# A change to a kernel

A Trainium2 kernel in raw Bass for eight cores. Each change is traced through the code before it is run; then its result is given, and at the end why.

## The inputs

From the reference program:

~~~python
D_MODEL = 1024
BATCH = 1
SEQ = 1024
DEPTH = 1
HEAD_DIM = 64
N_HEADS_A = 8
N_HEADS_B = 8
N_KV_B = 2
GQA_GROUP = N_HEADS_B // N_KV_B
D_A = N_HEADS_A * HEAD_DIM
D_B = N_HEADS_B * HEAD_DIM
D_KV_B = N_KV_B * HEAD_DIM
D_MIX = D_A + D_B
SPLITS = (D_A, 2 * D_A, 3 * D_A, 4 * D_A, 4 * D_A + D_B, 4 * D_A + D_B + D_KV_B, 4 * D_A + D_B + 2 * D_KV_B)
D_IN = 4 * D_A + 2 * D_B + 2 * D_KV_B
DIL_PATTERNS = ((128, 1), (512, 4), (2048, 16))
BLOCK = 128
GRID_W = 64
ROPE_THETA = 10000.0
N_BUCKETS = 32
MAX_DISTANCE = 1024
PLE_DIM = 256
EPS = 1e-6
NEG_INF = -1e30
kernel_name = "hybrid_dilated_gqa2drope_encoder_layer"
_drawn_inputs = setup_inputs
def setup_inputs(seed: int = 0) -> dict:
    key = jax.random.key(seed)
    ks = jax.random.split(key, 13)
    f32 = jnp.float32
    x = jax.random.normal(ks[0], (BATCH, SEQ, D_MODEL), f32)
    p = jax.random.normal(ks[1], (DEPTH, BATCH, SEQ, PLE_DIM), f32)
    ln_g = 1.0 + 0.02 * jax.random.normal(ks[2], (DEPTH, D_MODEL), f32)
    w_in = jax.random.normal(ks[3], (DEPTH, D_MODEL, D_IN), f32) * D_MODEL ** -0.5
    qn_a = 1.0 + 0.02 * jax.random.normal(ks[4], (DEPTH, HEAD_DIM), f32)
    kn_a = 1.0 + 0.02 * jax.random.normal(ks[5], (DEPTH, HEAD_DIM), f32)
    qn_b = 1.0 + 0.02 * jax.random.normal(ks[6], (DEPTH, HEAD_DIM), f32)
    kn_b = 1.0 + 0.02 * jax.random.normal(ks[7], (DEPTH, HEAD_DIM), f32)
    w_out = jax.random.normal(ks[8], (DEPTH, D_MIX, D_MODEL), f32) * D_MIX ** -0.5
    w_ple = jax.random.normal(ks[9], (DEPTH, PLE_DIM, D_MODEL), f32) * PLE_DIM ** -0.5
    w_pgate = jax.random.normal(ks[10], (DEPTH, D_MODEL, D_MODEL), f32) * D_MODEL ** -0.5
    rel_bias = 0.5 * jax.random.normal(ks[11], (N_BUCKETS, N_HEADS_A), f32)
    return {"x": x, "p": p, "ln_g": ln_g, "w_in": w_in, "qn_a": qn_a, "kn_a": kn_a,
            "qn_b": qn_b, "kn_b": kn_b, "w_out": w_out, "w_ple": w_ple,
            "w_pgate": w_pgate, "rel_bias": rel_bias}
def setup_inputs(seed=0):
    import zlib
    import numpy as np
    out = dict(_drawn_inputs(seed))
    spreads = {}
    factors = {'ln_g': 8.0,
     'qn_a': 8.0,
     'kn_a': 8.0,
     'qn_b': 8.0,
     'kn_b': 8.0,
     'rel_bias': 2.916,
     'p': 3.567,
     'w_ple': 3.582,
     'w_pgate': 5.101}
    for name, (base, spread) in spreads.items():
        noise = np.random.default_rng([zlib.crc32(name.encode()), seed]).standard_normal(out[name].shape)
        drawn = base * np.exp(spread * noise) if base else spread * noise
        out[name] = __import__('jax').numpy.asarray(drawn.astype(out[name].dtype))
    for name, factor in factors.items():
        out[name] = (out[name] * factor).astype(out[name].dtype)
    return out
~~~

## The kernel

This version passes the check below. Parts that the changes do not touch are left out, as marked.

~~~python
import math
from contextlib import ExitStack
import concourse.bass as bass
import numpy as np
from concourse import mybir
F32 = mybir.dt.float32
F32R = mybir.dt.float32r
ACT = mybir.ActivationFunctionType
ALU = mybir.AluOpType
AX = mybir.AxisListType
CORES = 8
P = 128
SEQ = 1024
D_MODEL = 1024
KT = D_MODEL // P
MT = SEQ // P
HD = 64
NA = NB = 8
NKV = 2
# ... lines 20 to 26 left out
KEYS_A = 2 * OWN + (RES - 1) * WIN
TILES_A = -(-KEYS_A // P)
# ... lines 29 to 32 left out
EPS = 1e-6
MASKED = 1e30
LAST_M = TILES_A - 1
TILE_ORDER = (LAST_M,) + tuple(range(LAST_M))
assert OWN == P and KEYS_A == 688 and TILES_A == 6 and LAST_A <= HD
# ... lines 38 to 46 left out
SLICES = []
for k in range(KT + 1):
    if k < KT:
        SLICES += [("in", k, KA, 512, TILES_A * (k == KT - 1))]
    if k:
        SLICES += [("in", k - 1, c0, 512, int(k == KT)) for c0 in (QA, QB)]
S_GATES = len(SLICES)
def kvb(k):
    return ("in", k, KVB, 256, MT // 2 * (k == KT - 1))
def gate(k):
    return [("in", k, c0, 512, int(k == KT - 1)) for c0 in (GA, GB)]
STEPS = []
for step in range(KT):
# ... lines 60 to 66 left out
    STEPS += [range(first, len(SLICES))]
S_VA = len(SLICES)
SLICES += [("in", k, VA, 512, TILES_A * (k == KT - 1)) for k in range(KT)]
V_LAST = 3
STEPS += [range(S_VA + k, S_VA + k + 1) for k in range(KT - V_LAST)]
S_OUT = len(SLICES)
# ... lines 73 to 82 left out
assert S_OUT > LO_RING and (LO_RING - HI_RING) % 2 == 0
# ... lines 84 to 87 left out
def in_pair(n):
    return S_OUT - LO_RING + 2 * n + 1 if n < LO_ONLY else S_OUT - RING_PAIRS + n
def lo_cell(s):
    if s < S_OUT:
        return s % LO_RING
    n = (s - S_OUT) % PAIRS
    return in_pair(n) % LO_RING if n < RING_PAIRS else LO_RING + n - RING_PAIRS
def by_pool(s):
    return S_OUT <= s < S_OUT + PAIRS or SLICES[s][0] == "in" and SLICES[s][2] == KVB
EARLY = 10
SPLIT_AT = {1: 10, 2: 11, 3: 12, 4: 13, 5: 14, 6: 15, 7: 16, 9: 17, 10: 18, 11: 19, 12: 20}
assert sorted(SPLIT_AT.values()) == list(range(EARLY, PAIRS))
def split_count(s):
# ... lines 101 to 110 stand in the diff
    with ctx:
        def alloc(stack, name, shape, dt=F32):
            return stack.enter_context(nc.sbuf_tensor(name, shape, dt))
        def sem(name):
            return ctx.enter_context(nc.semaphore(name))
        strip_t = nc.dram_tensor("strip_scratch", (NA, STRIP), F32, kind="Internal")
        ident = alloc(ctx, "ident", [P, P])
        hi_ring = alloc(ctx, "w_high", [P, HI_RING, 512], F32R)
# ... lines 119 to 125 left out
        gates = alloc(ctx, "gates", [P, D_MODEL])
        x_n2 = alloc(ctx, "x_rows2", [P, D_MODEL])
        small = alloc(ctx, "small", [P, 256])
# ... lines 129 to 132 left out
        with ExitStack() as st:
            xnT = alloc(st, "xnT", [P, 2, KT, P], F32R)
            xnew = alloc(st, "xnew", [P, D_MODEL])
            sg = alloc(st, "sg", [P, D_MODEL])
            ofin = alloc(st, "ofin", [P, D_MODEL])
# ... lines 138 to 147 left out
        with ExitStack() as st:
            VB = alloc(st, "VB", [P, MT, NKV, 2 * HD], F32R)
# ... lines 150 to 160 left out
        with ExitStack() as st:
            alloc(st, "raw_0", [P, 8, 512])
            rawKB = alloc(st, "rawKB", [P, MT, NKV, HD])
        with ExitStack() as st:
            alloc(st, "raw_1", [P, 8, 512])
            x_n = [alloc(st, f"x_rows{i}", [P, D_MODEL]) for i in range(2)]
        with ExitStack() as st:
            VAT = alloc(st, "VA", [P, TILES_A, NA, 2 * HD], F32R)
        alloc(ctx, "place4", [P, TILES_A * NA * 2 * HD])
        with ExitStack() as st:
            sq = alloc(st, "sq", [P, 2, 512])
            rope_tmp = alloc(st, "rope_tmp", [P, 2, 512])
# ... lines 173 to 178 left out
        with ExitStack() as st:
            tab_k = alloc(st, "tab_k", [P, 4, MT, HD // 2])
        with ExitStack() as st:
            xo = alloc(st, "x_own", [P, D_MODEL])
        alloc(ctx, "place6", [P, D_MODEL])
        tab_q = alloc(ctx, "tab_q", [P, 4, HD // 2])
        cs = alloc(ctx, "cos_sin", [P, 2, MT, HD // 2])
# ... lines 186 to 189 left out
        with ExitStack() as st:
            yT = alloc(st, "yT", [P, 2, KT, P], F32R)
            PT = alloc(st, "PT", [P, 2, MT, 2, P], F32R)
            U = alloc(st, "U", [P, BIASES, KEYS_A])
            ynat = alloc(st, "ynat", [P, D_MODEL])
# ... lines 195 to 203 left out
        gT = small[:, 0:8]
        msx = small[:, 8:8 + MT + 1]
        eps64 = small[:, 17:17 + MT + 1]
        rstd = small[:, 26:26 + MT + 1]
        ones = small[:, 35:36]
        negmax = small[:, 40:56]
        den = small[:, 56:72]
        rden = small[:, 72:88]
        ss = small[:, 96:160].rearrange("p (i h) -> p i h", h=8)
        ssk = small[:, 160:176].rearrange("p (m h) -> p m h", h=NKV)
        relb = small[0:N_BUCKETS, 176:184]
        ps = ctx.enter_context(nc.psum_tensor("ps", [P, 8, 512], F32))
        gain_in = sem("gain_in")
        ident_in = sem("ident_in")
        warm_set = sem("warm_set")
        bias_in = sem("bias_in")
        tables_in = sem("tables_in")
        x_in = [sem(f"x_in{k}") for k in range(KT)]
        xn_in = [sem(f"xn_in{i}") for i in range(ROW_BUFFERS)]
        xn_sq = sem("xn_sq")
        x_first = [sem(f"x_first{i}") for i in range(2)]
        relb_split, onehot_set = sem("relb_split"), sem("onehot_set")
        x_hi, x_lo = sem("x_hi"), sem("x_lo")
        w_in_s = [sem(f"w_in_s{i}") for i in range(LO_CELLS)]
        w_hi, w_lo_pool, w_lo_dve = sem("w_hi"), sem("w_lo_pool"), sem("w_lo_dve")
        w_used, acc_ready = sem("w_used"), sem("acc_ready")
        strip_mm, strip_add, strip_out = sem("strip_mm"), sem("strip_add"), sem("strip_out")
        u_in = [sem(f"u_in{i}") for i in range(BIASES)]
        dve, pool = sem("dve"), sem("pool")
        ones_set = sem("ones_set")
        stat_sum = sem("stat_sum")
# ... lines 235 to 241 stand in the diff
        va_hi, va_lo = sem("va_hi"), sem("va_lo")
        low_zero, pad_zero, va_zero = sem("low_zero"), sem("pad_zero"), sem("va_zero")
        s_ready, max_done, exp_done = sem("s_ready"), sem("max_done"), sem("exp_done")
        t_ready, pt_hi, pv_done = sem("t_ready"), sem("pt_hi"), sem("pv_done")
        pt_lo = sem("pt_lo")
        ot_out, ot_done, y_ready = sem("ot_out"), sem("ot_done"), sem("y_ready")
        den_inv, gate_div, y_read, y_done = sem("den_inv"), sem("gate_div"), sem("y_read"), sem("y_done")
        yt_ready, yt_hi, yt_lo = sem("yt_ready"), sem("yt_hi"), sem("yt_lo")
        own_in, p_in, p_split = sem("own_in"), sem("p_in"), sem("p_split")
        xn_add, xn_t, xn_hi, xn_lo = sem("xn_add"), sem("xn_t"), sem("xn_hi"), sem("xn_lo")
        gate_ready = sem("gate_ready")
        sig_done, out_calc, out_dma = sem("sig_done"), sem("out_calc"), sem("out_dma")
        weights = {"in": w_in, "out": w_out, "ple": w_ple, "pgate": w_pgate}
        def x_part(part, k, c0, c1):
            return hT[:, k, part * (SEQ + HD) + c0:part * (SEQ + HD) + c1]
        def x_raw(k, c0, c1):
            return hT_in[:, k, SEQ + HD + c0:SEQ + HD + c1]
        def late_place(n):
            return (n >= IN_HT) + (n >= IN_KB) + (n >= IN_VB) - 1
        def high(s):
            n, w = (s - S_OUT) % PAIRS, SLICES[s][3]
            if s < S_OUT:
# ... lines 264 to 269 left out
        def low(s):
            n, w = (s - S_OUT) % PAIRS, SLICES[s][3]
            if s < S_OUT or n < RING_PAIRS:
                return lo_ring[:, lo_cell(s), 0:w]
            return (late_ht, late_kb, late_vb)[late_place(n)][:, n - (IN_HT, IN_KB, IN_VB)[late_place(n)], 1, 0:w]
        def loaded(s):
            n, w = (s - S_OUT) % PAIRS, SLICES[s][3]
            if s < S_OUT or n < RING_PAIRS:
# ... lines 278 to 286 left out
        def high_free(eng, s):
            if HI_RING <= s < S_OUT:
                wait_used(eng, s - HI_RING)
        def low_free(eng, s):
            n = s - S_OUT
# ... lines 292 to 308 left out
        def strip_bank(b):
            return ps[0:NA, 7 - b % 2, :]
        def item_bank(j):
            return ps[:, 7 - j % 2, :]
        def item_rows(i):
            return slice(0, HD if i == LAST_M else P)
        def stat_of(m):
            return slice(MT, MT + 1) if m == LAST_M else slice(m, m + 1)
# ... lines 317 to 323 stand in the diff
            if step < KT - 2:
                return by_act(STEPS[step + 2])
            return range(S_VA + min(2 * (step - KT + 2), step - KT + 4),
                         S_VA + min(2 * (step - KT + 3), step - KT + 5, KT))
        ROWS = [slice(0, HD), slice(HD, P)]
        def item_highs(j):
            i, bank = ITEM_ORDER[j], item_bank(j)
            if i < TILES_A:
                n = P if i != TILES_A - 1 else LAST_A
# ... lines 333 to 339 left out
        def item_lows(j):
            i = ITEM_ORDER[j]
            if i < TILES_A:
# ... lines 343 to 356 left out
        def tiles_of(u):
            return TILES_A if u >= NB else MT
# ... lines 359 to 367 left out
        def s_banks(u):
            b = 6 if u % 2 == 0 else 0
            return ps[:, b:b + 2, :].rearrange("p b n -> p (b n)")
        def t_tiles(u, b):
            return range(4 * b, min(4 * b + 4, tiles_of(u)))
        def pt_place(u, b, part):
            n = len(t_tiles(u, b))
            return (ps[:, 2 + b, 0:n * P].rearrange("p (t q) -> p t q", q=P), PT[:, u % 2, 4 * b:4 * b + n, part, :])
        OT_BANK = ps[:, 4, 0:2 * P]
        Y_BANK = ps[:, 5, :].rearrange("p (i d) -> p i d", d=2 * HD)
        def y_cols(g):
            c0 = D_MODEL // 2 + 256 * g if g < 2 else 256 * (g - 2)
            return slice(c0, c0 + 256)
# ... lines 381 to 383 left out
        def yt_place(n, part):
            blocks = YT_PARTS[n][0]
            bank = ps[:, YT_BANKS[n], :].rearrange("p (j n) -> p j n", n=P)
            return bank[:, blocks[0] % 4:blocks[0] % 4 + len(blocks)], yT[:, part, blocks[0]:blocks[-1] + 1, :]
        PARTS = ((0, 0, 512, 6), (1, 0, 256, 7), (1, 256, 512, 0))
        def gate_bank(n):
            _, c0, c1, bank = PARTS[n]
            return ps[:, bank, 0:c1 - c0]
        def out_cols(n):
            c, c0, c1, _ = PARTS[n]
            return slice(512 * c + c0, 512 * c + c1)
        block = ctx.enter_context(nc.Block())
        @block.sync
        def _(sp):
            def load_slice(s):
                w, k, c0, n, _ = SLICES[s]
                low_free(sp, s)
                sp.dma_start(loaded(s), weights[w][0, k * P:(k + 1) * P, c0:c0 + n])\
                    .then_inc(w_in_s[lo_cell(s)], 16)
# ... lines 403 to 405 left out
            for s in range(S_GATES):
                _, k, c0, _, _ = SLICES[s]
                if s == 0:
                    for c in range(2):
                        sp.dma_start(x_raw(0, 512 * c, 512 * c + 512), xT[0:P, 512 * c:512 * c + 512])\
                            .then_inc(x_first[c], 16)
                        if c == 0:
                            load_slice(0)
                    continue
# ... lines 415 to 425 stand in the diff
            for s in range(S_OUT + 2, S_OUT + 8):
                load_slice(s)
            sp.wait_ge(kb_norm, 1)
            sp.dma_start(xo[:, :], x_rows[0:P, :]).then_inc(own_in, 16)
            def load_bias(h):
                if h >= BIASES:
                    sp.wait_ge(max_done, NB + h - BIASES + 1)
# ... lines 433 to 439 left out
            for s in range(S_OUT + 8, S_OUT + IN_KB):
                load_slice(s)
# ... lines 442 to 445 left out
            for s in range(S_OUT + IN_KB, S_OUT + IN_VB):
                load_slice(s)
            load_bias(BIASES)
            for s in range(S_OUT + IN_VB, S_OUT + PAIRS):
                load_slice(s)
            for h in range(BIASES + 1, NA):
                load_bias(h)
            for s in range(S_OUT + PAIRS, NS):
                load_slice(s)
# ... lines 455 to 459 left out
        def _(gp):
            n = [0]
            def link(ins):
                n[0] += 1
                ins.then_inc(pool, 1)
                gp.wait_ge(pool, n[0])
            gp.memset(msx, 1.0)
            gp.memset(ones, 1.0).then_inc(ones_set, 1)
            def zero_pad(j):
                if j < 2:
                    gp.wait_ge(t_ready, 2 * (NB - 2 + j) + 2)
                gp.memset(probs[:, j * PAD_A + KEYS_A:(j + 1) * PAD_A], 0.0).then_inc(pad_zero, 1)
            def split_slice(s):
                slice_in(gp, s)
                high_free(gp, s)
                link(gp.tensor_copy(high(s), loaded(s)))
                gp.tensor_tensor(low(s), loaded(s), high(s).bitcast(F32), ALU.subtract).then_inc(w_lo_pool, 1)
            def ot_add(u):
                gp.wait_ge(ot_out, u + 1)
                if u >= 2:
                    gp.wait_ge(y_ready, u - 1)
                gp.tensor_tensor(OTs[:, u % 2, :], OTc[:, u % 2, 0:P], OTc[:, u % 2, P:], ALU.add)\
                    .then_inc(ot_done, 1)
# ... lines 483 to 489 stand in the diff
                gp.wait_ge(y_read, g + 1)
                gp.wait_ge(gate_div, g + 1)
                gp.tensor_tensor(ynat[:, y_cols(g)], ysum[:, g % 2, :], gates[:, y_cols(g)], ALU.mult)\
                    .then_inc(y_done, 1)
            def split_p():
                gp.wait_ge(p_in, 16)
                link(gp.tensor_copy(pTr[:, 0], pTs[:, :, :]))
                gp.tensor_tensor(pTr[:, 1], pTs[:, :, :], pTr[:, 0].bitcast(F32), ALU.subtract).then_inc(p_split, 1)
            for s in range(S_GATES, S_VA):
                if s == STEPS[2].stop:
                    gp.wait_ge(bias_in, 48)
                    gp.tensor_copy(onehot[:, :], onehot_in[:, :]).then_inc(onehot_set, 1)
                if by_pool(s):
                    split_slice(s)
            gp.wait_ge(kb_norm, 1)
            for s in range(S_OUT, S_OUT + EARLY):
                split_slice(s)
            for u in range(UNITS):
# ... lines 508 to 519 left out
                if u in SPLIT_AT:
                    split_slice(S_OUT + SPLIT_AT[u])
# ... lines 522 to 526 left out
        def _(act):
            act.dma_start(gT, ln_g).then_inc(gain_in, 16)
            def hi_slice(s):
                slice_in(act, s)
                high_free(act, s)
                act.activation(high(s), loaded(s), ACT.Copy).then_inc(w_hi, 1)
            def load_rows(m):
                if m >= ROW_BUFFERS:
                    act.wait_ge(xn_sq, m - ROW_BUFFERS + 1)
                act.dma_start(xn[m % ROW_BUFFERS][:, :], x_rows[m * P:(m + 1) * P, :])\
                    .then_inc(xn_in[m % ROW_BUFFERS], 16)
            def square_rows(m):
                act.wait_ge(xn_in[m % ROW_BUFFERS], 16 * (m // ROW_BUFFERS + 1))
# ... lines 540 to 546 stand in the diff
                if s == 0:
                    for c in range(2):
                        c0, c1 = 512 * c, 512 * c + 512
                        act.wait_ge(x_first[c], 16)
                        act.activation(x_part(0, 0, c0, c1), x_raw(0, c0, c1), ACT.Copy, scale=gT[:, 0:1])\
                            .then_inc(x_hi, 1)
                        if c == 0:
                            hi_slice(0)
                    continue
                if col == KA:
# ... lines 557 to 571 stand in the diff
                if j >= 2:
                    act.wait_ge(item_red, j - 1)
                rows = item_rows(i)
                act.activation(sq[rows, j % 2, :], raw[rows, i, :], ACT.Square).then_inc(item_sq, 1)
            def item_rooted(j):
# ... lines 577 to 583 stand in the diff
                act.wait_ge(item_t, j + 1)
                if j == 8:
                    act.wait_ge(strip_out, 16)
                for src, dst in item_highs(j):
                    ins = act.activation(dst, src, ACT.Copy)
                ins.then_inc(item_hi, 1)
            item_squares(0)
            item_squares(1)
            def kv_out():
                for b in range(MT // 2):
                    act.wait_ge(acc_ready, ACC2 + b + 1)
                    kv = ps[:, b, :].rearrange("p (t c) -> p t c", t=2)
                    act.activation(rawKB[:, 2 * b:2 * b + 2, :, :].rearrange("p t h d -> p t (h d)"),
                                   kv[:, :, 0:NKV * HD], ACT.Copy).then_inc(kb_raw, 1)
                    for t in range(2):
                        m = 2 * b + t
                        act.activation(VB[:, m, :, 0:HD],
                                       kv[:, t, NKV * HD:].rearrange("p (h d) -> p h d", d=HD),
                                       ACT.Copy, scale=rstd[:, m:m + 1]).then_inc(vb_hi, 1)
# ... lines 603 to 622 stand in the diff
                if item_sum_at(step + 1) is not None and 0 < step < KT - 1:
# ... lines 624 to 639 stand in the diff
                rows, src = slice(0, P), ps[:, m, :]
                if m == LAST_M:
                    act.activation(va_end[:, :], ps[HD:, m, :], ACT.Copy).then_inc(va_end_out, 1)
                    act.wait_ge(va_end_sum, 1)
                    rows, src = slice(0, HD), va_end[:, :]
                act.activation(VAT[rows, m, :, 0:HD], src.rearrange("p (h d) -> p h d", d=HD), ACT.Copy,
                               scale=rstd[rows, stat_of(m)]).then_inc(va_hi, 1)
            def exp(u):
# ... lines 648 to 655 left out
            def pt_high(u, b):
# ... lines 657 to 660 left out
                act.activation(dst, src, ACT.Copy).then_inc(pt_hi, 1)
            def ot_copy(u):
# ... lines 663 to 665 left out
                act.activation(OTc[:, u % 2, :], OT_BANK, ACT.Copy).then_inc(ot_out, 1)
            def yt_high(n):
                act.wait_ge(yt_ready, n + 1)
                src, dst = yt_place(n, 0)
                act.activation(dst, src, ACT.Copy).then_inc(yt_hi, 1)
            for m in range(TILES_A):
                if m == 2:
                    exp(0)
                if m == TILES_A - 1:
# ... lines 675 to 690 left out
            for q in range(PAIRS, LATE):
                if q == PAIRS + 3:
                    yt_high(2)
                hi_slice(S_OUT + q)
            for c in range(2):
                act.wait_ge(xn_t, c + 1)
                act.activation(xnT[:, 0, 4 * c:4 * c + 4, :], ps[:, 2 + c, :].rearrange("p (j n) -> p j n", n=P),
                               ACT.Copy).then_inc(xn_hi, 1)
            for q in range(LATE, NS - S_OUT):
                hi_slice(S_OUT + q)
# ... lines 701 to 704 left out
        def _(dv):
            n = [0]
            def link(ins):
                n[0] += 1
                ins.then_inc(dve, 1)
                dv.wait_ge(dve, n[0])
            def lo_slice(s):
                dv.wait_ge(w_hi, split_count(s))
                dv.tensor_tensor(low(s), loaded(s), high(s).bitcast(F32), ALU.subtract).then_inc(w_lo_dve, 1)
            dv.memset(gates[:, 0:512], 0.0).then_inc(warm_set, 1)
# ... lines 715 to 717 left out
            def tables():
                dv.wait_ge(tables_in, 32)
                dv.scalar_tensor_tensor(out=gains[:, 4], in0=gains[:, 0], scalar=-float(HD) ** 0.5,
                                        in1=gains[:, 1], op0=ALU.mult, op1=ALU.mult)
                link(dv.tensor_scalar(gains[:, 2], gains[:, 2], -float(HD) ** 0.5, None, ALU.mult))
                for t, (tab, odd) in enumerate(((0, 0), (1, 1), (1, 0), (0, 1))):
                    dv.tensor_tensor(tab_q[:, t], cs[:, tab, 0], gains[:, 2, odd::2], ALU.mult)
                    ins = dv.tensor_tensor(tab_k[:, t], cs[:, tab],
                                           gains[:, 3, odd::2].unsqueeze(1).broadcast_to([P, MT, HD // 2]),
                                           ALU.mult)
                link(ins)
            def bias_table():
                dv.wait_ge(bias_in, 48)
# ... lines 731 to 736 stand in the diff
                for c in range(col == KA and (2 if k == 0 else 1)):
                    c0, c1 = (512 * c, 512 * c + 512) if k == 0 else (0, SEQ)
                    dv.wait_ge(x_hi, k + 1 + (c if k == 0 else 1))
                    def x_low(dst, c0, c1):
                        return dv.scalar_tensor_tensor(out=dst, in0=x_raw(k, c0, c1), scalar=gT[:, k:k + 1],
                                                       in1=x_part(0, k, c0, c1).bitcast(F32),
                                                       op0=ALU.mult, op1=ALU.subtract)
                    if c1 == SEQ:
                        link(x_low(hT[:, k, SEQ:SEQ + HD], SEQ - HD, SEQ))
                    x_low(x_part(1, k, c0, c1), c0, c1).then_inc(x_lo, 1)
                    if k == 0 and c == 0:
# ... lines 748 to 757 stand in the diff
                    dv.tensor_tensor(raw[0:HD, m, :], ps[0:HD, m, :], raw[0:HD, m, :], ALU.add).then_inc(raw_dve, 1)
                elif m < 7:
                    dv.tensor_copy(raw[:, m, :], ps[:, m, :]).then_inc(raw_dve, 1)
                else:
                    dv.tensor_copy(raw[:, m, :].rearrange("p (j g d) -> p g j d", g=NKV, d=HD),
                                   ps[:, m, :].rearrange("p (g j d) -> p g j d", g=NKV, d=HD)).then_inc(raw_dve, 1)
            def rope(x1, x2, tab, tmp1, tmp2):
                dv.tensor_tensor(tmp1, x2, tab(1), ALU.mult)
                dv.tensor_tensor(tmp2, x1, tab(2), ALU.mult)
                link(dv.tensor_tensor(x1, x1, tab(0), ALU.mult))
                link(dv.tensor_tensor(x2, x2, tab(3), ALU.mult))
                dv.tensor_tensor(x1, x1, tmp1, ALU.subtract)
                return dv.tensor_tensor(x2, x2, tmp2, ALU.add)
            def item_sums(j):
                i = ITEM_ORDER[j]
                dv.wait_ge(item_sq, j + 1)
                rows = item_rows(i)
                dv.tensor_reduce(ss[rows, i, :], sq[rows, j % 2, :].rearrange("p (h d) -> p h d", d=HD), AX.X, ALU.add)\
                    .then_inc(item_red, 1)
            def item_normed(j):
                i = ITEM_ORDER[j]
# ... lines 779 to 781 left out
                link(dv.reciprocal(norms, norms))
                r = raw[rows, i, :].rearrange("p (h d) -> p h d", d=HD)
                ins = dv.tensor_tensor(r, r, norms.unsqueeze(2).broadcast_to([norms.shape[0], 8, HD]), ALU.mult)
                if i == 6:
                    link(ins)
                    ins = dv.tensor_tensor(r, r, gains[:, 4].unsqueeze(1).broadcast_to([P, 8, HD]), ALU.mult)
                if i == 7:
                    link(ins)
                    tmp = rope_tmp[:, :, 0:256].rearrange("p t (h d) -> p t h d", d=HD // 2)
# ... lines 791 to 793 left out
                ins.then_inc(item_norm, 1)
            def item_low(j):
                dv.wait_ge(item_hi, j + 1)
                for src, high, dst in item_lows(j):
                    ins = dv.tensor_tensor(dst, src, high.bitcast(F32), ALU.subtract)
                ins.then_inc(item_lo, 1)
            def strip_sum(b):
                n0, n1 = 512 * b, min(512 * b + 512, STRIP)
# ... lines 802 to 813 stand in the diff
                    src = ps[:, m // 2, :].rearrange("p (t g h d) -> p t g h d", t=2, g=2, d=HD)[:, m % 2, 1]
# ... lines 815 to 830 stand in the diff
                                      .broadcast_to([P, MT * NKV, HD]), ALU.mult))
                tmp = rope_tmp[:, :, :].rearrange("p t (m h d) -> p t m h d", h=NKV, d=HD // 2)
                rope(rawKB[:, :, :, 0::2], rawKB[:, :, :, 1::2],
# ... lines 834 to 869 stand in the diff
                m = TILE_ORDER[i]
                rows, src = slice(0, P), ps[:, m, :]
                if m == LAST_M:
                    dv.wait_ge(va_end_out, 1)
                    dv.tensor_tensor(va_end[:, :], ps[0:HD, m, :], va_end[:, :], ALU.add).then_inc(va_end_sum, 1)
                    rows, src = slice(0, HD), va_end[:, :]
                dv.wait_ge(va_hi, i + 1)
                dv.scalar_tensor_tensor(out=VAT[rows, m, :, HD:], in0=src.rearrange("p (h d) -> p h d", d=HD),
                                        scalar=rstd[rows, stat_of(m)], in1=VAT[rows, m, :, 0:HD].bitcast(F32),
                                        op0=ALU.mult, op1=ALU.subtract).then_inc(va_lo, 1)
            def largest(u):
# ... lines 881 to 889 left out
                dv.tensor_tensor_reduce(out=probs_of(u), in0=s_banks(u)[:, 0:KEYS_A], in1=bias,
                                        scale=1.0, scalar=3e38, op0=ALU.add, op1=ALU.min,
# ... lines 892 to 899 left out
            def y_sums(g):
# ... lines 901 to 903 left out
                dv.tensor_reduce(ysum[:, g % 2, :].rearrange("p (i d) -> p i d", d=HD),
                                 Y_BANK.rearrange("p i (part d) -> p i d part", part=2), AX.X, ALU.add)\
# ... lines 906 to 910 left out
            for m in range(TILES_A):
                if m == 1:
                    largest(0)
                if m == 2:
                    dv.wait_ge(item_t, N_ITEMS)
                    dv.memset(VAT[HD:, LAST_M].bitcast(F32), 0.0).then_inc(va_zero, 1)
                if m == 3:
                    largest(1)
                if m == TILES_A - 1:
# ... lines 920 to 936 left out
            def add_x(c):
# ... lines 938 to 941 left out
                dv.tensor_tensor(xnew[:, cols], ps[:, OUT_BANKS[c], :], xo[:, cols], ALU.add).then_inc(xn_add, 1)
# ... lines 943 to 957 left out
            for i, (c, c0, c1, _) in enumerate(PARTS):
# ... lines 959 to 961 left out
                dv.tensor_tensor(ofin[:, cols], sg[:, cols], xnew[:, cols], ALU.add).then_inc(out_calc, 1)
        @block.tensor
        def _(pe):
# ... lines 965 to 972 left out
            def project(s, tiles, bank0, used=True):
                _, k, _, w, done = SLICES[s]
                rhs = [high(s), low(s)]
                for m in tiles:
                    if w == 512:
                        dst, first, signal = ps[:, bank0 + m, :], k == 0, bool(done)
                    else:
                        dst = ps[:, m // 2, w * (m % 2):w * (m % 2) + w]
# ... lines 981 to 983 left out
                    if w == 512 and m == LAST_M:
# ... lines 985 to 992 left out
            def bank_free(s, b):
                if s < S_GATES:
# ... lines 995 to 999 left out
                else:
                    pe.wait_ge(gate_done, b - 3)
            pe.wait_ge(warm_set, 1)
            for _ in range(WARM_UP):
                pe.matmul(ps[:, 0, 0:WARM_COLS], gates[:, 0:P], gates[:, 0:WARM_COLS], start=True, stop=True)
            def first_slice(k):
                w_parts = [high(k), low(k)]
                for part_x, part_w in ((0, 0), (1, 0), (0, 1)):
                    for m in range(TILES_A):
# ... lines 1009 to 1015 left out
                        if m < LAST_M:
                            pe.matmul(ps[:, m, :], x_part(part_x, k, m * P, (m + 1) * P), w_parts[part_w],
                                      start=k + part_x + part_w == 0, stop=False)
                product_last(ps[:, LAST_M, :], k, w_parts, k == 0, False)\
                    .then_inc(w_used, 1)
            for s in range(S_GATES):
                _, k, c0, _, _ = SLICES[s]
# ... lines 1023 to 1025 left out
                if c0 == KA:
                    pe.wait_ge(x_lo, k + 2)
                wait_split(pe, s)
                project(s, range(TILES_A) if c0 == KA else (0,), {KA: 0, QA: 6, QB: 7}[c0])
            def strip(b):
                n0, n1 = 512 * b, min(512 * b + 512, STRIP)
                dst = strip_bank(b)[:, 0:n1 - n0]
                if b == 0:
                    pe.wait_ge(bias_in, 48)
                    pe.wait_ge(relb_split, 1)
                    pe.wait_ge(onehot_set, 1)
                    pe.wait_ge(raw_dve, 4)
# ... lines 1038 to 1044 stand in the diff
                if j < 8:
# ... lines 1046 to 1057 stand in the diff
                    else:
                        src = rawKB[:, 4 * (i - 8) + t, :, :].rearrange("p h d -> p (h d)")
                    n = src.shape[0]
                    ins = pe.transpose(item_bank(j)[:, t * P:t * P + n], src, ident[0:n, 0:n])
                ins.then_inc(item_t, 1)
            def scores(u):
                dilated, h, g, pair = unit(u)
                if u == 0:
                    pe.wait_ge(item_lo, N_ITEMS)
# ... lines 1067 to 1071 left out
                for c0 in (0, 512):
                    c1 = min(c0 + 512, keys_of(u))
                    dst = s_banks(u)[:, c0:c1]
                    high, low = (QAH, QAL) if dilated else (QBH, QBL)
                    keys = KTA[:, g, pair, c0:c1] if dilated else KTB[:, g, c0:c1]
# ... lines 1077 to 1080 left out
            for step in range(2 * KT):
                if item_at(step) is not None:
                    transpose_item(item_at(step))
                for s in STEPS[step] if step < len(STEPS) else ():
                    c0 = SLICES[s][2]
                    wait_split(pe, s)
                    project(s, range({KVB: MT, VA: TILES_A}.get(c0, 1)), {GA: 4, GB: 5}.get(c0, 0))
                    if s == STEPS[step][0] and step in STRIP_STEPS:
                        strip(STRIP_STEPS[step])
            def transpose_probs(u):
# ... lines 1091 to 1093 left out
                for b in range(2):
# ... lines 1095 to 1098 left out
                    for kt in t_tiles(u, b):
                        ins = pe.transpose(ps[:, 2 + b, (kt % 4) * P:(kt % 4 + 1) * P],
                                           padded_of(u)[:, kt * P:(kt + 1) * P], ident[:, :])
                    ins.then_inc(t_ready, 1)
            def values(u):
                dilated, h, _, _ = unit(u)
                pe.wait_ge(pt_lo, 2 * u + 2)
                if u == 0:
                    pe.wait_ge(va_lo, TILES_A)
# ... lines 1108 to 1279 left out
~~~

## The check

Each version is built for the chip and then run in the instruction-level simulator with its race detector on. The run must end, and the outputs must be finite and agree with the reference within bounds. A version can fail by a data race, a semaphore race, a deadlock, NaN or inf, wrong values, a read of memory that it has not written, or a refusal by the build. The simulator fills memory that was never written with NaN and refuses most reads of bytes that still belong to an earlier tile.

## Change 1, to the kernel above

~~~diff
--- before.py
+++ after.py
@@ -101,10 +101,11 @@
     return sum(by_pool(q) == by_pool(s) for q in range(s + 1))
 ITEM_ORDER = (0, 6, 7, 1, 2, 3, 4, 5, 8, 9)
 SUM_STEP = (0, 1, 2, 4, 5, 6, 7, 8)
-STRIP_STEPS = {1: 0, 2: 1, 5: 2}
-ROW_BUFFERS = 3
-SQUARES = {0: (0,), 1: (1, 2), 2: (3,), 3: (4,), 4: (5,), 5: (6, 7)}
-STATS = {1: (0, 1), 4: (1, 4), 5: (4, MT + 1)}
+STRIP_STEPS = {1: 0, 2: 1, 4: 2}
+ITEM_STEPS = (2, 3, 5, 6, 7, 8, 9, 10, 13, 14)
+ROW_BUFFERS, EARLY_ROWS = 3, 5
+SQUARES = {0: 5, 1: 6, 2: 7}
+STATS_STEP = 3
 def hybrid_layer(nc, xT, x_rows, pT, ln_g, w_in, w_out, w_ple, w_pgate, rel_bias,
                  gains_c, ident_c, onehot_c, mask_c, cs_c, out):
     ctx = ExitStack()
@@ -235,7 +236,8 @@
         x_root, rstd_ready = sem("x_root"), sem("rstd_ready")
         raw_act, raw_dve = sem("raw_act"), sem("raw_dve")
         item_sq, item_red, item_root, item_norm = sem("item_sq"), sem("item_red"), sem("item_root"), sem("item_norm")
-        kb_sum, kb_root, kb_norm = sem("kb_sum"), sem("kb_root"), sem("kb_norm")
+        kb_sq, kb_sum, kb_root, kb_norm = sem("kb_sq"), sem("kb_sum"), sem("kb_root"), sem("kb_norm")
+        gate_silu = sem("gate_silu")
         item_t, item_hi, item_lo = sem("item_t"), sem("item_hi"), sem("item_lo")
         kb_raw, vb_hi, vb_lo, gate_done = sem("kb_raw"), sem("vb_hi"), sem("vb_lo"), sem("gate_done")
         va_end_out, va_end_sum = sem("va_end_out"), sem("va_end_sum")
@@ -317,7 +319,7 @@
         def item_sum_at(step):
             return SUM_STEP.index(step) if step in SUM_STEP else None
         def item_at(step):
-            return item_sum_at(step - 2) if step - 2 in SUM_STEP else {13: 8, 14: 9}.get(step)
+            return ITEM_STEPS.index(step) if step in ITEM_STEPS else None
         def by_act(slices):
             return [s for s in slices if not by_pool(s)]
         def slices_of(step):
@@ -415,11 +417,9 @@
                 if c0 == KA:
                     sp.dma_start(x_raw(k, 0, SEQ), xT[k * P:(k + 1) * P, :]).then_inc(x_in[k], 16)
                 load_slice(s)
-            for s in range(S_GATES, STEPS[1].stop):
-                load_slice(s)
             for dst, src, arrived in constants:
                 sp.dma_start(dst, src).then_inc(arrived, 16)
-            for s in range(STEPS[1].stop, S_OUT + 2):
+            for s in range(S_GATES, S_OUT + 2):
                 load_slice(s)
             sp.wait_ge(strip_add, 3)
             sp.dma_start(strip_t.ap(), strip_s[:, :]).then_inc(strip_out, 16)
@@ -483,7 +483,7 @@
             def divide_gate(g):
                 gt = gates[:, y_cols(g)].rearrange("p (i d) -> p i d", d=HD)
                 gp.wait_ge(den_inv, g + 1)
-                gp.wait_ge(gate_done, 2)
+                gp.wait_ge(gate_silu, 1)
                 gp.tensor_tensor(gt, gt, rden[:, 4 * g:4 * g + 4].unsqueeze(2).broadcast_to([P, 4, HD]), ALU.mult)\
                     .then_inc(gate_div, 1)
             def gate_heads(g):
@@ -540,7 +540,7 @@
                 rows = xn[m % ROW_BUFFERS][:, :]
                 act.activation(rows, rows, ACT.Square, accum_out=msx[:, m:m + 1]).then_inc(xn_sq, 1)
             act.wait_ge(ones_set, 1)
-            act.activation(small[:, 36:37], ones, ACT.Copy)
+            act.activation(small[:, 36:37], ones, ACT.Sqrt)
             act.wait_ge(gain_in, 16)
             for s in range(S_GATES):
                 _, k, col, _, _ = SLICES[s]
@@ -557,15 +557,27 @@
                     act.wait_ge(x_in[k], 16)
                     act.activation(x_part(0, k, 0, SEQ), x_raw(k, 0, SEQ), ACT.Copy, scale=gT[:, k:k + 1])\
                         .then_inc(x_hi, 1)
+                if s == S_GATES - 2:
+                    for m in range(ROW_BUFFERS):
+                        load_rows(m)
                 hi_slice(s)
-            for step in range(2):
-                for s in by_act(STEPS[step]):
-                    hi_slice(s)
-            for m in range(ROW_BUFFERS):
-                load_rows(m)
-            for m in range(0, 8, 2):
+            def raw_out(m):
                 act.wait_ge(acc_ready, ACC1 + m + 1)
                 act.activation(raw[:, m, :], ps[:, m, :], ACT.Copy).then_inc(raw_act, 1)
+            gate0, gate1 = by_act(STEPS[1])
+            for m in range(ROW_BUFFERS):
+                square_rows(m)
+            for m in range(ROW_BUFFERS, 2 * ROW_BUFFERS):
+                load_rows(m)
+            hi_slice(gate0)
+            for m in range(ROW_BUFFERS, EARLY_ROWS):
+                square_rows(m)
+            for m in range(2 * ROW_BUFFERS, MT):
+                load_rows(m)
+            for m in range(0, 6, 2):
+                raw_out(m)
+            hi_slice(gate1)
+            raw_out(6)
             def item_squares(j):
                 i = ITEM_ORDER[j]
                 act.wait_ge(raw_dve if i % 2 else raw_act, i // 2 + 1)
@@ -577,7 +589,7 @@
                 i = ITEM_ORDER[j]
                 rows = item_rows(i)
                 act.wait_ge(item_red, j + 1)
-                act.wait_ge(stat_sum, 3 if 4 <= i < TILES_A else 2 if 1 <= i < 4 else 1)
+                act.wait_ge(stat_sum, 2 if i == LAST_M else 1)
                 act.activation(ss[rows, i, :], ss[rows, i, :], ACT.Sqrt,
                                bias=eps64[rows, stat_of(i if i < TILES_A else 0)]).then_inc(item_root, 1)
             def item_high(j):
@@ -603,20 +615,25 @@
             def gates_out():
                 for c in range(2):
                     act.wait_ge(acc_ready, ACC2 + 5 + c)
-                    act.activation(gates[:, 512 * c:512 * c + 512], ps[:, 4 + c, :], ACT.Silu,
+                    act.activation(gates[:, 512 * c:512 * c + 512], ps[:, 4 + c, :], ACT.Copy,
                                    scale=rstd[:, 0:1]).then_inc(gate_done, 1)
+            def kb_square():
+                act.wait_ge(kb_raw, MT // 2)
+                act.wait_ge(item_norm, ITEM_ORDER.index(7) + 1)
+                act.activation(rope_tmp[:, :, :].rearrange("p t n -> p (t n)"),
+                               rawKB[:, :, :, :].rearrange("p m h d -> p (m h d)"), ACT.Square).then_inc(kb_sq, 1)
             for step in range(2 * KT):
-                if step < KT and item_sum_at(step - 1) is not None:
+                if step < KT and item_sum_at(step - 1) is not None and step < KT - 1:
                     item_rooted(item_sum_at(step - 1))
-                if step == 6:
-                    act.wait_ge(stat_sum, 3)
+                if step == STATS_STEP + 1:
+                    act.wait_ge(stat_sum, 2)
                     act.activation(rstd, msx, ACT.Sqrt).then_inc(x_root, 1)
                 if step == KT - 1:
                     act.wait_ge(rstd_ready, 1)
-                    item_squares(7)
                     kv_out()
                     item_rooted(6)
-                if step == KT - 1:
+                    item_high(item_at(step))
+                    item_squares(7)
                     gates_out()
                 if step == KT:
                     item_rooted(7)
@@ -624,16 +641,18 @@
                     item_squares(item_sum_at(step + 1))
                 for s in slices_of(step):
                     hi_slice(s)
-                if item_at(step) is not None:
+                if item_at(step) is not None and step != KT - 1:
                     item_high(item_at(step))
-                for m in SQUARES.get(step, ()):
-                    square_rows(m)
-                for m in SQUARES.get(step, ()):
-                    if m + ROW_BUFFERS < MT:
-                        load_rows(m + ROW_BUFFERS)
+                if step in SQUARES:
+                    square_rows(SQUARES[step])
+                if step == KT:
+                    kb_square()
                 if step == KT + 1:
                     act.wait_ge(kb_sum, 1)
                     act.activation(ssk, ssk, ACT.Sqrt).then_inc(kb_root, 1)
+                if step == KT + 4:
+                    act.wait_ge(gate_done, 2)
+                    act.activation(gates[:, :], gates[:, :], ACT.Silu).then_inc(gate_silu, 1)
             def va_high(i):
                 m = TILE_ORDER[i]
                 act.wait_ge(acc_ready, ACC3 + i + 1)
@@ -731,6 +750,12 @@
                 link(dv.tensor_copy(relb_r[0:N_BUCKETS], relb))
                 dv.tensor_tensor(relb_r[N_BUCKETS:], relb, relb_r[0:N_BUCKETS].bitcast(F32), ALU.subtract)\
                     .then_inc(relb_split, 1)
+            def row_stats(c0, c1):
+                dv.wait_ge(xn_sq, min(c1, MT))
+                if c1 > MT:
+                    link(dv.tensor_copy(msx[0:HD, MT:], msx[P - HD:, MT - 1:MT]))
+                link(dv.tensor_scalar(msx[:, c0:c1], msx[:, c0:c1], 1.0 / D_MODEL, EPS, ALU.mult, ALU.add))
+                dv.tensor_scalar(eps64[:, c0:c1], msx[:, c0:c1], HD * EPS, None, ALU.mult).then_inc(stat_sum, 1)
             dv.wait_ge(gain_in, 16)
             for s in range(S_GATES):
                 _, k, col, _, _ = SLICES[s]
@@ -748,10 +773,14 @@
                         lo_slice(0)
                 if s:
                     lo_slice(s)
-            for step in range(2):
-                for s in by_act(STEPS[step]):
-                    lo_slice(s)
+            bias_table()
+            tables()
+            gate0, gate1 = by_act(STEPS[1])
+            lo_slice(gate0)
             for m in range(1, 8, 2):
+                if m == 7:
+                    row_stats(0, EARLY_ROWS)
+                    lo_slice(gate1)
                 dv.wait_ge(acc_ready, ACC1 + m + 1)
                 if m == LAST_M:
                     link(dv.tensor_copy(raw[0:HD, m, :], ps[HD:, m, :]))
@@ -802,12 +831,6 @@
                 dv.wait_ge(strip_mm, b + 1)
                 dv.tensor_tensor(strip_s[:, n0:n1], strip_bank(b)[:, 0:n1 - n0], strip_s[:, n0:n1], ALU.add)\
                     .then_inc(strip_add, 1)
-            def row_stats(c0, c1):
-                dv.wait_ge(xn_sq, min(c1, MT))
-                if c1 > MT:
-                    link(dv.tensor_copy(msx[0:HD, MT:], msx[P - HD:, MT - 1:MT]))
-                link(dv.tensor_scalar(msx[:, c0:c1], msx[:, c0:c1], 1.0 / D_MODEL, EPS, ALU.mult, ALU.add))
-                dv.tensor_scalar(eps64[:, c0:c1], msx[:, c0:c1], HD * EPS, None, ALU.mult).then_inc(stat_sum, 1)
             def vb_low():
                 for m in range(MT):
                     dv.wait_ge(vb_hi, 2 * (m // 2) + 2)
@@ -815,16 +838,14 @@
                     dv.scalar_tensor_tensor(out=VB[:, m, :, HD:], in0=src, scalar=rstd[:, m:m + 1],
                                             in1=VB[:, m, :, 0:HD].bitcast(F32), op0=ALU.mult,
                                             op1=ALU.subtract).then_inc(vb_lo, 1)
-            def dense_keys():
-                dv.wait_ge(kb_raw, MT // 2)
-                dv.wait_ge(dve, n[0])
-                dv.wait_ge(item_norm, 8)
-                kb = rawKB[:, :, :, :].rearrange("p m h d -> p (m h) d")
+            def dense_key_sums():
+                dv.wait_ge(kb_sq, 1)
                 kb2 = rope_tmp[:, :, :].rearrange("p t n -> p (t n)").rearrange("p (i d) -> p i d", d=HD)
-                link(dv.tensor_tensor(kb2, kb, kb, ALU.mult))
                 link(dv.tensor_reduce(ssk.rearrange("p m h -> p (m h)"), kb2, AX.X, ALU.add))
                 dv.tensor_tensor(ssk, ssk, eps64[:, 0:MT].unsqueeze(2).broadcast_to([P, MT, NKV]), ALU.add)\
                     .then_inc(kb_sum, 1)
+            def dense_keys():
+                kb = rawKB[:, :, :, :].rearrange("p m h d -> p (m h) d")
                 dv.wait_ge(kb_root, 1)
                 link(dv.reciprocal(ssk, ssk))
                 link(dv.tensor_tensor(kb, kb, ssk.rearrange("p m h -> p (m h)").unsqueeze(2)
@@ -834,36 +855,31 @@
                      lambda t: tab_k[:, t].unsqueeze(2).broadcast_to([P, MT, NKV, HD // 2]),
                      tmp[:, 0], tmp[:, 1]).then_inc(kb_norm, 1)
             for step in range(2 * KT):
-                if step in STATS and step == 1:
-                    row_stats(*STATS[step])
-                if step < KT and item_sum_at(step - 1) is not None:
+                if step < KT - 1 and item_sum_at(step - 1) is not None:
                     item_normed(item_sum_at(step - 1))
                 if step == KT:
                     item_normed(7)
-                if item_sum_at(step) is not None and step < KT:
+                if item_sum_at(step) is not None and step < KT - 1:
                     item_sums(item_sum_at(step))
-                if step == 6:
+                if step == STATS_STEP:
+                    row_stats(EARLY_ROWS, MT + 1)
+                if step == STATS_STEP + 2:
                     dv.wait_ge(x_root, 1)
                     dv.reciprocal(rstd, rstd).then_inc(rstd_ready, 1)
                     dv.wait_ge(rstd_ready, 1)
                 if step in STRIP_STEPS:
                     strip_sum(STRIP_STEPS[step])
-                if step != KT - 1:
-                    for s in slices_of(step):
-                        lo_slice(s)
-                if step in STATS and step > 1:
-                    row_stats(*STATS[step])
-                if step == 0:
-                    bias_table()
-                    tables()
                 if step == KT - 1:
                     vb_low()
                     item_normed(6)
-                    for s in slices_of(step):
-                        lo_slice(s)
+                    item_low(item_at(step))
                     item_sums(7)
-                if item_at(step) is not None:
+                for s in slices_of(step):
+                    lo_slice(s)
+                if item_at(step) is not None and step != KT - 1:
                     item_low(item_at(step))
+                if step == KT:
+                    dense_key_sums()
                 if step == KT + 1:
                     dense_keys()
             def va_low(i):
@@ -1038,7 +1054,7 @@
                 elif b == 1:
                     pe.wait_ge(raw_act, 4)
                 else:
-                    pe.wait_ge(item_lo, 3)
+                    pe.wait_ge(item_lo, 1)
                 pe.matmul(dst, relb_r[:, :], onehot[:, n0:n1], start=True, stop=True).then_inc(strip_mm, 1)
             def transpose_item(j):
                 i = ITEM_ORDER[j]
@@ -1046,12 +1062,10 @@
                     pe.wait_ge(item_norm, j + 1)
                 else:
                     pe.wait_ge(kb_norm, 1)
-                if j < 2:
+                if j < 3:
                     pe.wait_ge(strip_add, j + 1)
-                else:
+                if j >= 2:
                     pe.wait_ge(item_lo, j - 1)
-                if j == 4:
-                    pe.wait_ge(strip_add, 3)
                 for t in range(4):
                     if i < 8:
                         src = raw[item_rows(i), i, t * P:(t + 1) * P]
~~~

### Trace

1. Hunks in order.
- Constants: strip 2 moves from step 5 to 4. `ITEM_STEPS` is new, `SQUARES` holds one row per step, `STATS` becomes `STATS_STEP = 3`. `SUM_STEP` is a context line and stays `(0, 1, 2, 4, 5, 6, 7, 8)`.
- Semaphores `kb_sq` and `gate_silu` are added.
- `item_at` now reads `ITEM_STEPS`.
- Sync: constants are issued before the slices from `S_GATES`.
- Pool: `divide_gate` waits on `gate_silu`.
- ACT prologue: Sqrt warm-up; row loads, squares, raw copies and two gate slices are reordered.
- `item_rooted`: new `stat_sum` thresholds.
- ACT step loop: `gates_out` copies, Silu comes later over `gates`; `kb_square` writes `rope_tmp`; step 7 is rebuilt.
- DVE: `row_stats` moves up, the prologue is reordered, `dense_keys` is split, the step loop is rebuilt.
- PE: strip 2 waits `item_lo` 1; `transpose_item` waits are regrouped.

2. Does strip 2 at step 4 collide in PSUM? `strip_bank(2)` is bank 7, `strip_bank(1)` is bank 6. Item 0 used bank 7 at step 2. The wait `item_lo, 1` comes after `item_low(0)`, which itself waits `item_hi` 1, so both readers of bank 7 are done. Item 2 uses bank 7 at step 5 and waits `strip_add, j + 1` = 3. Item 1 in bank 6 waits `strip_add` 2. These close on `pe.wait_ge(strip_add, j + 1)`.

3. Row buffers. ACT issues loads 0 to 2 during the prologue and squares 0, 1, 2. `load_rows(3..5)` wait `xn_sq` 1, 2, 3, already produced by earlier ACT instructions. Squares 3 and 4 bring `xn_sq` to 5; loads 6 and 7 wait 4 and 5. Squares 5, 6, 7 run at steps 0, 1, 2. Each reload waits for completion of the square of the buffer's previous tenant, so the in-place square is not overwritten early.

4. Statistics. `row_stats(0, 5)` waits `xn_sq` 5 and touches columns 0 to 4; ACT's accumulator later writes columns 5 to 7. The second call, DVE step 3, waits `xn_sq` 8 and covers columns 5 to 8. ACT's Sqrt of all `msx` at step 4 waits `stat_sum` 2. Item i = 5 (`LAST_M`) needs column 8 and waits 2; the others use columns 0 to 4, covered by 1. Closed by those counts.

5. Gate change. `gates_out` writes with Copy and increments `gate_done` twice. At step 12 ACT waits `gate_done` 2, applies Silu in place and increments `gate_silu`. Pool reads only after `gate_silu` 1. The same-engine read is held by the semaphore wait.

6. `kb_square`: `rawKB` has 8·2·64 = 1024 elements per partition and `rope_tmp` 2·512 = 1024. It waits `kb_raw` 4 and `item_norm` 3, since `ITEM_ORDER.index(7)` = 2, so item i = 7 has finished with `rope_tmp`. `dense_key_sums` waits `kb_sq`; the later rope's writes come after its linked reduction. No overlap remains.

7. The ACT prologue's raw copies and the DVE prologue's raw copies cover m = 0, 2, 4, 6 and 1, 3, 5, 7 still. `gate0, gate1 = by_act(STEPS[1])` needs exactly two slices, and removal of the `STEPS[0]` loop needs none there; the lines that build these steps are left out, so this is not settled. `hi_slice(gate1)` follows ACT's m = 4 copy and `lo_slice(gate1)` precedes DVE's m = 7; no ACT wait in between depends on DVE's m = 7.

8. DVE step loop by hand, KT = 8. `item_sum_at` gives step 0→0, 1→1, 2→2, 4→3, 5→4, 6→5, 7→6, 8→7.
- `if item_sum_at(step) is not None and step < KT - 1: item_sums(...)`: steps 0, 1, 2, 4, 5, 6 give sums 0 to 5.
- `if step < KT - 1 and item_sum_at(step - 1) is not None: item_normed(...)`: steps 1, 2, 3, 5, 6 give normed 0 to 4.
- At step 7 both guards are false. The old guards were `step < KT`, which gave `item_normed(5)` and `item_sums(6)` there.
- The step 7 block contains `vb_low()`, `item_normed(6)`, `item_low(item_at(step))`, `item_sums(7)`; step 8 has `item_normed(7)`.
Is `item_sums(6)` called anywhere else? The whole DVE loop stands in the diff, and only `item_sums(7)` is explicit. So `item_sums(6)` and `item_normed(5)` have been dropped.

9. ACT side. Rooted by the loop: the guard `and step < KT - 1` gives steps 1, 2, 3, 5, 6, items 0 to 4. At step 7 `item_rooted(5)` is excluded and the block runs `act.wait_ge(rstd_ready, 1)`, `kv_out()`, `item_rooted(6)`. Item 6's squares were issued at step 6, so `item_sq` is not the obstacle. `item_rooted(6)` begins with `act.wait_ge(item_red, j + 1)`, that is `item_red` ≥ 7.

10. What is `item_red` then? `item_sums` is printed in full and increments it once per call. Six calls, 0 to 5, make 6. The seventh possible call is `item_sums(7)`, behind `item_normed(6)` and `item_low(4)` on the DVE queue. Could DVE reach it? `vb_low` is satisfied by `kv_out`. Part of `item_normed` (its wait on the root) is left out, but the next call settles it alone: `item_at(7)` is `ITEM_STEPS.index(7)` = 4, and `item_low(4)` does `dv.wait_ge(item_hi, 5)`. ACT has issued `item_high` for items 0 to 3 at steps 2, 3, 5, 6, so `item_hi` is at most 4. `item_high(4)` stands after `item_rooted(6)` in ACT's step 7 block. Moreover, `item_sums(7)` waits `item_sq` 8, from `item_squares(7)`, which also stands after `item_rooted(6)`.

11. Thus ACT waits for `item_red` 7, whose only remaining increment lies behind DVE waits that only later ACT instructions meet. The Trainium skill's pages on the engines describe both queues as strict FIFO, so neither can step past its wait. PE also needs `item_norm` for item 5 at step 8 and does not supply these counts.

12. Weighing: steps 2 to 6 found ordered accesses, and step 7 leaves only the unseen slice lists. Steps 8 to 11 give a cycle that holds on every schedule, caused by step 7 losing `item_sums(6)`, `item_rooted(5)` and `item_normed(5)`. The forecast is a deadlock between the Scalar and Vector engines at step 7.

Verdict before the run: it deadlocks (chance of passing: 3 in 100).

### Result

The version deadlocked.

~~~text
DeadlockException: Deadlock detected!
simulate(): machine quiescent with 17 timeline(s) still parked — deadlock:
  core 0 I-1246: parked on SemWait { wait: SyncWait { sync_type: semaphore, id: 171, ant_name: Some("item_root"), wait_mode: sem_ge_imm, wait_value: Some(7), wait_reg: None }, receive_overhead_ns: 7 }
  core 0 I-175: parked on SemWait { wait: SyncWait { sync_type: semaphore, id: 151, ant_name: Some("w_used"), wait_mode: sem_ge_imm, wait_value: Some(43), wait_reg: None }, receive_overhead_ns: 0 }
  core 0 I-2053: parked on SemWait { wait: SyncWait { sync_type: semaphore, id: 172, ant_name: Some("item_norm"), wait_mode: sem_ge_imm, wait_value: Some(6), wait_reg: None }, receive_overhead_ns: 12 }
[cut]
~~~

## Trying a fix

Steps 8 to 11 found this fault. The DVE line parks on item_root 7 in item_normed(6), the PE line on item_norm 6; the ACT line is cut. SUM_STEP must place sums 0 to 6 before step 7 and keep item 7 outside the guards, mending all three lost calls.

~~~diff
--- before.py
+++ after.py
@@ -101,5 +101,5 @@
     return sum(by_pool(q) == by_pool(s) for q in range(s + 1))
 ITEM_ORDER = (0, 6, 7, 1, 2, 3, 4, 5, 8, 9)
-SUM_STEP = (0, 1, 2, 4, 5, 6, 7, 8)
+SUM_STEP = (0, 1, 2, 3, 4, 5, 6, 8)
 STRIP_STEPS = {1: 0, 2: 1, 4: 2}
 ITEM_STEPS = (2, 3, 5, 6, 7, 8, 9, 10, 13, 14)
~~~

Sums 0 to 6 now run at steps 0 to 6, roots and norms 0 to 5 at steps 1 to 6, and step 7 supplies item 6. Each square comes one step before its sum, and item 7 is squared only once, since entry 8 lies beyond the guards. Items 3 to 6 run earlier, but their raw copies and first statistics are ready. A later fault in the Silu or dense-key lines may still be hidden. Chance of passing: 84 in 100.

The patched version passed the check.

The run confirms that the one changed line completes the sequence for all eight items, on the simulator only, since the patched version was not run on a chip. It cures the fault. It keeps the change's guards but places the squares and sums of items 3 to 6, and the roots and normalizations of items 3 to 5, one step earlier than the old table did; the root and normalization of item 6 stay at step 7. "SUM_STEP must" is too strong: widening the three guards to `step < KT` is another place to mend. "Each square comes one step before its sum" fails for item 1, squared before the loop, and for item 7, squared and summed at step 7.

## Why change 1 failed

The deciding rule comes from the code: a counted wait such as `act.wait_ge(item_red, j + 1)` is met only once `item_sums` has made `j + 1` increments, so the schedule in `SUM_STEP` and the guards that read it have to agree. Before the change, the bound `step < KT` let step 7 issue what the table placed there. The Trainium skill says that the Scalar and Vector queues are strict FIFO, so a chip would hang too (not run).

The trace in hindsight. Steps 8 to 10 decided it, and they hold: they list the calls dropped at step 7 and count `item_red` to 6.

Step 10 left open the omitted wait inside `item_normed` and relied on `item_low(4)`. By the message, the Vector engine likely stops at that omitted wait, one call earlier, and the cycle is the same. Step 7's doubt about the unprinted slice lists closes for the simulator: the patched version leaves the two-slice unpacking unchanged and passes. The Scalar wait on `item_red` does not appear in the printed part of the message and rests on the code. The forecast's reserve about the Silu and dense-key lines brought no second fault.

To carry over. When a loop guard is narrowed to take one step out and that step is rewritten by hand, list every per-item call that the guard made at that step. Then either move those calls in the schedule or write them out, and check that each counted semaphore still reaches its next wait.
